# A change to a kernel

A Trainium2 kernel in raw Bass. Each change is traced through the code before it is run; then its result is given, and at the end why.

## The inputs

From the reference program:

~~~python
D_MODEL = 1024
BATCH = 1
SEQ = 128
DEPTH = 2
DEC_BATCH = 1
DEC_SEQ = 128
PAST_LEN = 128
GRID_W = 64
MIX_WIDTH = D_MODEL
HEAD_DIM = 64
ATT_WIDTH = MIX_WIDTH // 2
N_ATT_HEADS = ATT_WIDTH // HEAD_DIM
N_KV_HEADS = N_ATT_HEADS // 4
ML_WIDTH = MIX_WIDTH - ATT_WIDTH
N_ML_HEADS = 4
ML_HEAD_DIM = ML_WIDTH // N_ML_HEADS
MLSTM_CHUNK = 64
Q_BLOCK = 128
ROPE_BASE = 10000.0
N_EXPERTS = 16
N_EXPERT_GROUPS = 4
EXPERTS_PER_GROUP = N_EXPERTS // N_EXPERT_GROUPS
TOP_K = 2
D_EXPERT = 512
EPS = 1e-6
IN_WIDTHS = (ATT_WIDTH, N_KV_HEADS * HEAD_DIM, N_KV_HEADS * HEAD_DIM,
             ML_WIDTH, ML_WIDTH, ML_WIDTH, ML_WIDTH, 2 * N_ML_HEADS, 2 * N_ML_HEADS)
D_IN = sum(IN_WIDTHS)
kernel_name = 'hybrid_mlstm_gqa_grouped_moe_diffusion_step'
_drawn_inputs = setup_inputs
def setup_inputs(seed: int = 0) -> dict:
    key = jax.random.key(seed)
    ks = jax.random.split(key, 26)
    nrm = lambda k, shape, s=1.0: jax.random.normal(k, shape, jnp.float32) * s
    L = DEPTH
    return {
        'x_prompt': nrm(ks[0], (BATCH, SEQ, D_MODEL)),
        'x_sample': nrm(ks[1], (DEC_BATCH, DEC_SEQ, D_MODEL)),
        'c': nrm(ks[2], (DEC_BATCH, D_MODEL)),
        'cache_k': nrm(ks[3], (DEC_BATCH, L, PAST_LEN, N_KV_HEADS, HEAD_DIM)),
        'cache_v': nrm(ks[4], (DEC_BATCH, L, PAST_LEN, N_KV_HEADS, HEAD_DIM)),
        'state_C': nrm(ks[5], (DEC_BATCH, L, 2, N_ML_HEADS, ML_HEAD_DIM, ML_HEAD_DIM), 0.3),
        'state_n': nrm(ks[6], (DEC_BATCH, L, 2, N_ML_HEADS, ML_HEAD_DIM), 0.3),
        'state_m': nrm(ks[7], (DEC_BATCH, L, 2, N_ML_HEADS), 0.5),
        'c_ctx': nrm(ks[8], (D_MODEL,)),
        'w_mod': nrm(ks[9], (L, D_MODEL, 6 * D_MODEL), 0.5 * D_MODEL ** -0.5),
        'b_mod': nrm(ks[10], (L, 6 * D_MODEL), 0.02),
        'g_mix': 1.0 + nrm(ks[11], (L, D_MODEL), 0.1),
        'g_ffn': 1.0 + nrm(ks[12], (L, D_MODEL), 0.1),
        'w_in': nrm(ks[13], (L, D_MODEL, D_IN), D_MODEL ** -0.5),
        'b_igate': nrm(ks[14], (L, 2, N_ML_HEADS), 0.1),
        'b_fgate': jnp.linspace(3.0, 6.0, N_ML_HEADS, dtype=jnp.float32) + nrm(ks[15], (L, 2, N_ML_HEADS), 0.1),
        'g_q': 1.0 + nrm(ks[16], (L, HEAD_DIM), 0.1),
        'g_k': 1.0 + nrm(ks[17], (L, HEAD_DIM), 0.1),
        'g_mh': 1.0 + nrm(ks[18], (L, ML_WIDTH), 0.1),
        'w_out': nrm(ks[19], (L, MIX_WIDTH, D_MODEL), MIX_WIDTH ** -0.5),
        'w_router': nrm(ks[20], (D_MODEL, N_EXPERTS), D_MODEL ** -0.5),
        'b_router': nrm(ks[21], (N_EXPERTS,), 0.01),
        'w_e_gate': nrm(ks[22], (L, N_EXPERTS, D_MODEL, D_EXPERT), D_MODEL ** -0.5),
        'w_e_up': nrm(ks[23], (L, N_EXPERTS, D_MODEL, D_EXPERT), D_MODEL ** -0.5),
        'w_e_down': nrm(ks[24], (L, N_EXPERTS, D_EXPERT, D_MODEL), D_EXPERT ** -0.5),
    }
def setup_inputs(seed=0):
    import zlib
    import numpy as np
    out = dict(_drawn_inputs(seed))
    spreads = {}
    factors = {'g_q': 5.595, 'state_m': 2.681}
    for name, (base, spread) in spreads.items():
        noise = np.random.default_rng([zlib.crc32(name.encode()), seed]).standard_normal(out[name].shape)
        drawn = base * np.exp(spread * noise) if base else spread * noise
        out[name] = __import__('jax').numpy.asarray(drawn.astype(out[name].dtype))
    for name, factor in factors.items():
        out[name] = (out[name] * factor).astype(out[name].dtype)
    return out
~~~

## The kernel

This version passes the check below. Parts that the changes do not touch are left out, as marked.

~~~python
from collections import deque
from contextlib import ExitStack
import numpy as np
import concourse.bass as bass
from concourse import mybir
F32 = mybir.dt.float32
I32 = mybir.dt.int32
BF16 = mybir.dt.bfloat16
ALU = mybir.AluOpType
ACT = mybir.ActivationFunctionType
AX_X = mybir.AxisListType.X
P = 128
D = 1024
KD = D // P
DEPTH = 2
NB = 2
TOK = NB * P
GRID_W = 64
HD = 64
NQ = 8
NKV = 2
MH = 4
MD = 128
ML = MH * MD
E = 16
GROUPS = 4
F = 512
KF = F // P
EPS = 1e-6
ROPE_BASE = 10000.0
SLOTS = 32
PLACES = NB * SLOTS
PAIRS = E // 2
QUADS = E // 4
QW4 = 4 * SLOTS
MOD = 6 * D
MODC = MOD // P
QW = (NQ + NKV) * HD
# ... lines 39 to 47 left out
C_ID, C_KEEP, C_COS, C_SIN, C_IOTA, C_TIE, C_SELG, C_SELR, C_END = (
# ... lines 49 to 59 left out
    half = HD // 2
# ... lines 61 to 74 left out
SECTION_CHUNKS = {(l, s): (16 * s, 16) for l in range(DEPTH) for s in range(3)}
# ... lines 76 to 82 left out
def last_section(l):
    return later_sections(l)[-1]
# ... lines 85 to 87 left out
LATE = KD * P
# ... lines 89 to 93 left out
def bank_plan():
# ... lines 95 to 97 left out
    def put(key, bank, signalled=True):
        plan[key] = (bank, uses[bank], fulls[bank])
        uses[bank] += 1
        fulls[bank] += signalled
# ... lines 102 to 108 left out
    for l in range(DEPTH):
# ... lines 110 to 137 left out
        at = [0]
# ... lines 139 to 162 left out
            put((("logits", b), l), 4 + b)
# ... lines 164 to 175 stand in the diff
            if pair % 2 == 1 and pair < PAIRS - 1:
                for i in range(4):
                    put((("gather", pair // 2 + 1, i), l), i % 2)
# ... lines 179 to 188 stand in the diff
def weight_plan():
# ... lines 190 to 192 left out
    def put(key):
        slot = order.popleft()
        plan[key] = (slot, uses.get(slot, 0), last.get(slot))
        uses[slot] = uses.get(slot, 0) + 1
        last[slot] = key
        order.append(slot)
# ... lines 199 to 224 left out
def build(nc, t):
    banks, weights = bank_plan(), weight_plan()
    with ExitStack() as ctx:
        def sem(name):
            return ctx.enter_context(nc.semaphore(name))
        def sb(name, shape, dt=F32, where=ctx):
            return where.enter_context(nc.sbuf_tensor(name, shape, dt))
        ps = [ctx.enter_context(nc.psum_tensor(f"ps{i}", [P, 512], F32)) for i in range(8)]
        ring = sb("ring", [P, RING, KD * WB])
# ... lines 234 to 236 left out
        xT = sb("xT", [P, KD, TOK])
        cT = sb("cT", [P, KD * NB + 30])
        cols = sb("cols", [P, DEPTH, ROWS_L])
        modc = sb("modc", [P, 2, MODC, NB])
# ... lines 241 to 247 left out
        C0 = sb("C0", [P, 2 * MH, MD + 1])
# ... lines 249 to 261 left out
        zeros = sb("zeros", [P, 1], BF16)
        count_i = sb("count_i", [P, DEPTH], I32)
        hT = sb("hT", [P, KD, TOK])
        ident = cst[:, C_ID:C_ID + P]
# ... lines 266 to 292 left out
        on = qkr[:, :, 0:NQ * HD]
        inter_s = hT.ap().rearrange("p k t -> p (k t)")[:, MH * TOK:MH * TOK + 6 * (MD + 1)].rearrange("p (n d e) -> p n d e", n=3, d=2)
        with ExitStack() as experts:
# ... lines 296 to 299 left out
            ye = sb("ye", [P, NB, D], where=experts)
# ... lines 301 to 310 left out
        gpick = lists[:, 4:8, :].rearrange("p k t -> p (k t)").rearrange("p (q b c) -> p q b c", q=QUADS, b=NB)
        hidT = ex[:, :].rearrange("p (k c) -> p k c", k=KF)
        scat = lists[:, 4:8, :]
        early = ye[:, :, :].rearrange("p b d -> p (b d)")
        awr = early[:, 0:(KD * NB + 1) * E]
        lr = early[:, 512:512 + TOK]
# ... lines 317 to 326 stand in the diff
        conde = prob[:, 1280:1280 + NB * KD].rearrange("p (b k) -> p b k", b=NB)
        bank_full = [sem(f"bank_full{i}") for i in range(8)]
        bank_read = [sem(f"bank_read{i}") for i in range(8)]
        slot_landed = [sem(f"slot_landed{i}") for i in range(OVER + 1)]
        mod_read = sem("mod_read")
        dve_step, act_step = sem("dve_step"), sem("act_step")
        const_in, x_in, cond_in, rows_in, small_in = (sem(n) for n in (
            "const_in", "x_in", "cond_in", "rows_in", "small_in"))
        gate_in = sem("gate_in")
        layer_in, state_out = sem("layer_in"), sem("state_out")
# ... lines 337 to 347 stand in the diff
                "spill_turn", "spill_landed", "spill_pick", "spill_gathered", "spill_in", "spill_hidden", "spill_exp",
                "spill_silu", "spill_act", "spill_turned", "spill_cols", "spill_down", "spill_back"))
        y_out, kv_out, m0_clear, eps_set = sem("y_out"), sem("kv_out"), sem("m0_clear"), sem("eps_set")
        first_read, last_half = sem("first_read"), sem("last_half")
        front_in = [sem(f"{g}_front_in") for g in HALVED]
        sum_step, late_step = sem("sum_step"), sem("late_step")
        def full(eng, key):
            bank, _, n = banks[key]
            eng.wait_ge(bank_full[bank], n + 1)
            return ps[bank]
        def taken(eng, *keys):
            for key in keys:
                bank, n, _ = banks[key]
                eng.wait_ge(bank_read[bank], n + 1)
        def free(key):
            return bank_read[banks[key][0]]
        def mod_row(l, s):
            n = section_slots(l, s)
            return ring[:, weights["mod", l, s, n - 1][0], 0:n * P]
# ... lines 367 to 381 left out
        def slot_space(slot):
# ... lines 383 to 392 stand in the diff
            return slot_space(SPILL_SLOTS[k])
# ... lines 394 to 403 left out
        def _(sp):
# ... lines 405 to 415 left out
            def was_read(key):
                if key[0] == "mod":
                    _, ml, ms, i = key
# ... lines 419 to 421 left out
                    if ms == 1 and i < section_slots(ml, ms) - 1:
                        sp.wait_ge(sum_step, sum_steps(ml) + 2 * NB * (i + 1))
                    elif ms == 3 and i < section_slots(ml, ms) - 1:
                        pass
                    elif i < section_slots(ml, ms) - 1:
                        sp.wait_ge(mod_read, section_reads(ml, ms, i + 1))
                    else:
                        full(sp, ("modcol", ml, ms))
                elif key[0] == "out":
                    full(sp, (("mix", 2 * key[2] + 1), key[1]))
                elif key[0] == "expert":
                    expert_read(*key[1:])
                else:
                    full(sp, ((key[0], 1), key[1]))
            def load_section(l, s, *which):
                first, chunks = SECTION_CHUNKS[l, s]
# ... lines 438 to 471 left out
            for l in range(DEPTH):
# ... lines 473 to 509 left out
                with sp.If(largest(sp, l) > SLOTS):
# ... lines 511 to 514 left out
                    with sp.Fori(0, E) as e:
                        sp.wait_ge(spill_turn[l], SPILLS * e + 1)
                        for k, w in enumerate((w_gate, w_up, w_down)):
# ... lines 518 to 528 stand in the diff
            def begin(key):
                bank, n, _ = banks[key]
                if n > 0:
                    pe.wait_ge(bank_read[bank], n)
                return ps[bank]
            def done(key, ins):
                ins.then_inc(bank_full[banks[key][0]], 1)
# ... lines 536 to 543 left out
            def late_rows(l, s):
                bank = begin(("modrow", l, s)) if s == 3 else ps[banks["modrow", l, s][0]]
                pe.wait_ge(late_step, NB * KD * (l + (s == 3)))
                for b in range(NB):
                    for g in range(4):
                        mm = pe.matmul(bank[32 * g:32 * g + 32, 0:LATE // 4], latelone[:, 31 - b:63 - b],
                                       latesum[b][:, g * LATE // 4:(g + 1) * LATE // 4], start=(s == 3 and b == 0), stop=(b == NB - 1),
                                       skip_group_check=s != 3)
                if s == 3:
                    done(("modrow", l, s), mm)
            def rows_past_late(l, s, *ks):
# ... lines 555 to 557 left out
                if 0 in ks:
                    pe.matmul(bank[:, :], zeros[:, :].broadcast_to([P, P]), zeros[:, :].broadcast_to([P, 512]), start=True, stop=False,
                              skip_group_check=True)
# ... lines 561 to 599 left out
            def section_columns(l, s):
                taken(pe, ("modrow", l, s))
                bank = begin(("modcol", l, s))
                for j in range(section_slots(l, s)):
                    mm = pe.transpose(bank[:, j * P:(j + 1) * P], mod_row(l, s)[:, j * P:(j + 1) * P], ident)
                done(("modcol", l, s), mm)
# ... lines 606 to 632 left out
            def warm(key, n, width=512):
                begin(key)
                for _ in range(n):
                    pe.matmul(ps[banks[key][0]][:, 0:width], zeros[:, :].broadcast_to([P, P]), zeros[:, :].broadcast_to([P, width]), start=True, stop=True)
# ... lines 637 to 677 left out
            for l in range(DEPTH):
# ... lines 679 to 942 left out
                fill = last_section(l)
                for i in range(4):
# ... lines 945 to 958 left out
                    if i == 2 and l + 1 < DEPTH:
                        rows_past_late(*fill, *FILLER[0])
                pe.wait_ge(part_ready, l + 1)
# ... lines 962 to 967 stand in the diff
                pe.wait_ge(sdot_ready, l + 1)
# ... lines 969 to 972 left out
                for b in range(NB):
                    taken(pe, (("logits", b), l))
                    mm = pe.matmul(bank[:, b * E:(b + 1) * E], lr[:, b * P:(b + 1) * P], cst[:, C_SELR:C_SELR + E],
                                   start=False, stop=(b == NB - 1), skip_group_check=True)
                done(("router", l), mm)
# ... lines 978 to 984 stand in the diff
                    if b == 1:
                        pe.wait_ge(h_p, HP_STEPS * l + (4, 6)[half])
                    if i != 2:
                        pe.wait_ge(h_a, HA_STEPS * l + 8 + (4, 8, None, 10)[i])
                    turned_rows = bank[:, :].rearrange("p (k q) -> p q k", k=KD)
                    for k in range(4):
                        mm = pe.transpose(turned_rows[:, 16 * k:16 * k + 16, :], h2[:, 4 * half + k, b * P:(b + 1) * P],
                                          ident.rearrange("p (q k) -> p q k", k=KD))
                    done((("tok", i), l), mm)
# ... lines 994 to 1002 left out
# ... lines 1003 to 1011 stand in the diff
# ... lines 1012 to 1040 left out
                def down(p):
                    w = [landed(("expert", l, p, 4 + j)).rearrange("p (k n) -> p k n", k=KF) for j in range(2)]
                    taken(pe, (("turn", p), l))
                    for part in range(2 if p == PAIRS - 1 else 1):
# ... lines 1045 to 1047 left out
                        for half in range(2):
                            key = (("down", p, half), l)
# ... lines 1050 to 1056 stand in the diff
                            if ks[-1] == KF - 1:
                                done(key, mm)
                def sums(b, dj):
                    return ps[4 + 2 * b + dj // 4][:, (dj % 4) * P:(dj % 4 + 1) * P]
# ... lines 1061 to 1067 left out
                def scatter_pair(p, lo, hi):
                    for dj in range(lo, hi):
                        if dj % 4 == 0:
                            taken(pe, (("down", p, dj // 4), l))
                        for b in range(NB):
                            r = slice(PLACES * b, PLACES * b + PLACES)
                            mm = pe.matmul(sums(b, dj), ye[r, p % 2, dj * P:(dj + 1) * P], scat[r, p // 2, p % 2 * P:(p % 2 + 1) * P],
# ... lines 1075 to 1080 stand in the diff
                        bank = begin((("scat", q), l))
# ... lines 1082 to 1090 left out
                def clear_sums():
                    for i in range(4):
                        taken(pe, (("scat", i), l))
                        begin((("y", i), l))
                        pe.matmul(ps[4 + i][:, :], zeros[:, :].broadcast_to([P, P]), zeros[:, :].broadcast_to([P, 512]), start=True, stop=False,
                                  skip_group_check=True)
                limit = []
                def pair(p):
                    q = p // 2
# ... lines 1100 to 1107 stand in the diff
                        scatter_quad(q - 1, 0, 4)
# ... lines 1109 to 1122 stand in the diff
                taken(pe, *[(("tok", i), l) for i in range(4)])
# ... lines 1124 to 1130 left out
                def spill(e, c):
                    n = SPILLS * e + c + 1
                    pe.wait_ge(spill_pick[l], n)
                    for k in range(KD):
                        for b in range(NB):
# ... lines 1136 to 1142 stand in the diff
                    for u in range(2):
# ... lines 1144 to 1153 left out
                    pe.wait_ge(spill_cols[l], n)
# ... lines 1155 to 1183 stand in the diff
            act.preload_act_table_set("natural_log_exp_and_others")
            for l in range(DEPTH):
                act.dma_start(rowsin[0:MODC, l, :], t["b_mod"][l].rearrange("(k c) -> k c", c=P)).then_inc(rows_in, 16)
# ... lines 1187 to 1192 left out
            for r in range(4):
                b, half = r // 2, r % 2
# ... lines 1195 to 1231 left out
            for l in range(DEPTH):
# ... lines 1233 to 1369 left out
                for h in range(MH):
                    ins = act.activation(cat[:, MH + h, 0:P], bank[:, h * P:(h + 1) * P], ACT.Copy,
                                         scale=cols[:, l, A_GMH + h:A_GMH + h + 1])
# ... lines 1373 to 1399 left out
                def pick_out(q, *which):
                    for i in which:
                        key = (("gather", q, i), l)
                        bank = full(act, key)
                        act.activation(xe[:, 2 * i:2 * i + 2, :].rearrange("p k (e b s) -> p b (k e) s", e=4, b=NB),
                                       bank[:, :].rearrange("p (b n s) -> p b n s", b=NB, n=8), ACT.Copy).then_inc(free(key), 1)
                def pair(p):
                    q, a = p // 2, p % 2
# ... lines 1408 to 1418 stand in the diff
                    bank = full(act, key)
# ... lines 1420 to 1430 stand in the diff
                    if p == 1:
                        count = largest(act, l)
                with act.If(count > SLOTS):
# ... lines 1434 to 1452 stand in the diff
            dve.memset(ones[:, :], 1.0).then_inc(ones_set, 1)
            dve.memset(zeros[:, :], 0.0).then_inc(ones_set, 1)
# ... lines 1455 to 1469 left out
            def modulation_columns(l, s):
                key = ("modcol", l, s)
                bank = full(dve, key)
                first, chunks = SECTION_CHUNKS[l, s]
                parts = 2 if (l, s) == last_section(0) else 1
                n = section_slots(l, s) // parts
                for part in range(parts):
                    span = slice(first + part * chunks // parts, first + (part + 1) * chunks // parts)
                    ins = dve.tensor_tensor(modc[:, l % 2, span, :].rearrange("p (g j) b -> p g j b", g=4),
                                            bank[:, part * n * P:(part + 1) * n * P].rearrange("p (j g r) -> p g j r", j=n, g=4)[:, :, :, 0:NB],
                                            per_col(cols[:, l, span].rearrange("p (g j) -> p g j", g=4), NB), ALU.add)
                ins.then_inc(free(key), 1)
                taken(dve, key)
                if s in (0, 2):
                    which, scale, g = (0, KD, A_GMIX) if s == 0 else (1, 4 * KD, A_GFFN)
                    dve.scalar_tensor_tensor(amp[:, l % 2, which, :, :], modc[:, l % 2, scale:scale + KD, :], 1.0,
                                             per_col(cols[:, l, g:g + KD], NB), ALU.add, ALU.mult).then_inc(mod_ready, 1)
# ... lines 1487 to 1531 left out
            def residual(l, name, gate, which=range(4)):
                for i in which:
                    key = ((name, i), l)
                    bank = full(dve, key)
                    for j in range(2):
                        for b in range(NB):
                            x = xT[:, 2 * i + j, b * P:(b + 1) * P]
                            c = j * TOK + b * P
                            ins = dve.scalar_tensor_tensor(x, bank[:, c:c + P], modc[:, l % 2, gate * KD + 2 * i + j, b:b + 1],
# ... lines 1541 to 1547 stand in the diff
                        dj, c = 4 * (i % 2) + j, i // 2
                        x = xT[:, dj, c * P:(c + 1) * P]
                        ins = dve.scalar_tensor_tensor(x, bank[:, j * P:(j + 1) * P], modc[:, l % 2, 5 * KD + dj, c:c + 1], x,
                                                       ALU.mult, ALU.add)
                    ins.then_inc(free(key), 1)
            for l in range(DEPTH):
# ... lines 1554 to 1845 left out
                step(dve.tensor_tensor(r(R_W), r(R_E), r(R_MASK), ALU.mult))
# ... lines 1847 to 1853 stand in the diff
                dve.tensor_copy(count_i[:, l:l + 1], r(R_X, 8, 9)).then_inc(free(key), 1)
                def pair(p):
                    n = 3 * PAIRS * l
                    dve.wait_ge(silu_exp, p + (PAIRS * l + 1))
# ... lines 1858 to 1860 left out
                    dve.wait_ge(silu_step, 3 * p + (n + 2))
                    dve.tensor_tensor(ex[:, :], full(dve, (("gate", p), l))[:, :], ex[:, :], ALU.mult).then_inc(silu_step, 1)
                    dve.wait_ge(silu_step, 3 * p + (n + 3))
                    dve.sem_inc(free((("gate", p), l)), 1)
# ... lines 1865 to 1880 stand in the diff
                        count = largest(dve, l)
                def spill(e, c):
# ... lines 1883 to 1890 left out
                    dve.wait_ge(spill_silu[l], m + 1)
                    for b in range(NB):
                        one = rt[:, R_G, bass.ds(e + b * E, 1)].broadcast_to([P, SLOTS])
                        ins = dve.tensor_tensor(sgate[:, b, :], spick[:, b, :], one, ALU.mult)
# ... lines 1895 to 1901 stand in the diff
                    dve.wait_ge(spill_silu[l], m + 3)
                    dve.reciprocal(some, some).then_inc(spill_silu[l], 1)
                    dve.wait_ge(spill_silu[l], m + 4)
                    dve.tensor_tensor(some, ps[2][0:PLACES, :], some, ALU.mult).then_inc(spill_silu[l], 1)
                    dve.wait_ge(spill_silu[l], m + 5)
                    dve.tensor_tensor(hid[0:PLACES, :, :].rearrange("p k q -> p q k"), ps[3][0:PLACES, :].rearrange("p (q k) -> p q k", k=KF),
                                      some.rearrange("p (q k) -> p q k", k=KF), ALU.mult).then_inc(spill_act[l], 1)
# ... lines 1909 to 1928 stand in the diff
                pool.dma_start(C0[:, :, 0:MD], t["state_C"][0, l].rearrange("a h d e -> d (a h) e")).then_inc(layer_in, 16)
# ... lines 1930 to 1955 left out
            for l in range(DEPTH):
# ... lines 1957 to 1976 left out
                taken(pool, (("C", MH - 1), l))
# ... lines 1978 to 1983 stand in the diff
                for k in range(6):
                    pool.tensor_scalar(h2[:, k, P:2 * P], sq2[:, k, P:2 * P], amp[:, l % 2, 1, k, 1:2],
                                       modc[:, l % 2, 3 * KD + k, 1:2], ALU.mult, ALU.add).then_inc(h_p, 1)
# ... lines 1987 to 1994 left out
                for h in range(2):
                    one = pick[:, 1, :, :].rearrange("p (q h e) c -> p q h e c", h=2, e=2)[:, :, 1 - h]
                    g = rt[:, R_G, E:2 * E].rearrange("p (q h e) -> p q h e", h=2, e=2)[:, :, 1 - h]
                    ins = pool.tensor_tensor(gpick[:, :, 1, h * PLACES:(h + 1) * PLACES].rearrange("p q (e c) -> p q e c", e=2),
                                             one, per_col(g, SLOTS), ALU.mult)
                ins.then_inc(gpick_ready, 1)
# ... lines 2001 to 2009 stand in the diff
        "b_router", "w_e_gate", "w_e_up", "w_e_down"]
_OUTS = [("y_prompt", (1, P, D)), ("y_sample", (1, P, D)), ("new_cache_k", (1, DEPTH, P, NKV, HD)),
# ... lines 2012 to 2027 left out
~~~

## The check

Each version is built for the chip and then run in the instruction-level simulator with its race detector on. The run must end, and the outputs must be finite and agree with the reference within bounds. A version can fail by a data race, a semaphore race, a deadlock, NaN or inf, wrong values, a read of memory that it has not written, or a refusal by the build. The simulator fills memory that was never written with NaN and refuses most reads of bytes that still belong to an earlier tile. The race detector takes semaphore waits and drains, with what follows from them, as order. Queue order serves between TensorE's matmuls and transposes, except in the row-tile case below; on another engine it does not order a compute instruction's write after an earlier compute instruction's read, whatever the distance. It also counts as data races, when nothing orders them, two engines on one PSUM bank and 32-partition quadrant, reads included; two matmuls from different row tiles of one tiling mode into one bank and quadrant; and two Pool instructions in which different Q7 cores both read or both write the same 16 partitions, the cores being counted from each operand's start partition. A wait on an engine's compute instruction covers its earlier compute instructions. Most reads of SBUF or PSUM bytes last written under another tensor's name are refused, padding included.

## Change 1, to the kernel above

~~~diff
--- before.py
+++ after.py
@@ -164,12 +164,17 @@
         turn("router")
         for i in range(4):
             turn(("tok", i))
+        if l + 1 == DEPTH:
+            put((("y", 0), l), 4)
+            put((("y", 1), l), 5)
         put(("pos", l), 6)
-        put(("count", l), 5)
+        if l + 1 == DEPTH:
+            put(("gt2", l), 6)
+        put(("count", l), 5 + l)
         for i, bank in enumerate((0, 3, 1, 2)):
             put((("gather", 0, i), l), bank)
-        for i in range(4):
-            put((("scat", i), l), 4 + i)
+        for i in range(4 if l + 1 < DEPTH else 2):
+            put((("scat", i), l), 4 + i + 2 * l)
         for pair in range(PAIRS):
             put((("gate", pair), l), 1)
             put((("up", pair), l), 2)
@@ -179,10 +184,8 @@
             put((("turn", pair), l), 3)
             put((("down", pair, 0), l), 3)
             put((("down", pair, 1), l), 2)
-        for i in range(4):
+        for i in range(4) if l + 1 < DEPTH else (2, 3):
             put((("y", i), l), 4 + i)
-    for r in range(4):
-        put(("out", r), r)
     return plan
 PROJ = {"mk": (1280, 512), "mq": (768, 512), "mv": (1792, 512), "aq": (0, 512), "akv": (512, 256),
         "mo": (2304, 512)}
@@ -317,10 +320,10 @@
         cmpa = early[:, 768:768 + P].rearrange("p (n i j) -> p n i j", i=4, j=4)
         late = lists[:, 0:4, :].rearrange("p k t -> p (k t)")
         spick, sgate = (late[:, c:c + PLACES].rearrange("p (b c) -> p b c", b=NB) for c in (0, PLACES))
-        sscat = late[0:PLACES, 128:128 + P]
+        sscat = late[:, 128:128 + P]
         shid = late[:, 384:384 + KF * PLACES].rearrange("p (k c) -> p k c", k=KF)
         xtok = ring[:, RING - 1, 0:NB * D].rearrange("p (b d) -> p b d", b=NB)
-        gated = hT[:, :, 0:P]
+        gt2 = C0[:, :, :].rearrange("p g e -> p (g e)")[:, 0:D]
         otok = sq2[:, :, :].rearrange("p k t -> p (k t)").rearrange("p (b d) -> p b d", b=NB)
         rowsin = prob[0:ROWS_L, 0:DEPTH * P].rearrange("p (l c) -> p l c", l=DEPTH)
         condr = prob[:, 1024:1024 + NB * KD].rearrange("p (b k) -> p b k", b=NB)
@@ -337,11 +340,11 @@
         names = ("ones_set cond_exp cond_silu mod_ready square_a square_v xr_ready h_a h_v h_p gate_plus awr_ready sdot_ready log1p scan_diff scan_exp "
                  "decay_exp decay_ready qk_sq qk_ssq qk_rstd qk_ready score_max kw_ready "
                  "head_rstd ml_ready head_sum part_ready c0_ready logit_max logit_exp mask_ready pick_ready gates_ready "
-                 "gpick_ready silu_exp silu_step gated_ready").split()
+                 "gpick_ready silu_exp silu_step gt2_bias").split()
         (ones_set, cond_exp, cond_silu, mod_ready, square_a, square_v, xr_ready, h_a, h_v, h_p, gate_plus, awr_ready, sdot_ready, log1p, scan_diff, scan_exp,
          decay_exp, decay_ready, qk_sq, qk_ssq, qk_rstd, qk_ready, score_max, kw_ready,
          head_rstd, ml_ready, head_sum, part_ready, c0_ready, logit_max, logit_exp, mask_ready, pick_ready, gates_ready,
-         gpick_ready, silu_exp, silu_step, gated_ready) = (sem(n) for n in names)
+         gpick_ready, silu_exp, silu_step, gt2_bias) = (sem(n) for n in names)
         (spill_turn, spill_landed, spill_pick, spill_gathered, spill_in, spill_hidden, spill_exp, spill_silu,
          spill_act, spill_turned, spill_cols, spill_down, spill_back) = (
             [sem(f"{n}{l}") for l in range(DEPTH)] for n in (
@@ -383,10 +386,13 @@
             if slot < RING:
                 return ring[:, slot, :]
             return over[:, :] if slot == OVER else beside[:, slot - RING, :]
-        def turned(p):
-            return p % 2 if p < PAIRS - 2 else 0
-        def out_rows(p):
-            if p < PAIRS - 2:
+        def turned(l, p):
+            return p % 2 if l + 1 < DEPTH and p < PAIRS - 2 else 0
+        def spilled(l, b):
+            first = (SLOTS if l + 1 < DEPTH else PLACES) * b
+            return slice(first, first + SLOTS)
+        def out_rows(l, p):
+            if l + 1 < DEPTH and p < PAIRS - 2:
                 return (slice(0, 64), p % 2), (slice(64, P), 1 - p % 2)
             return ((slice(0, P), p % 2),)
         def spill_weights(k):
@@ -518,11 +524,10 @@
                             sp.dma_start(spill_weights(k).rearrange("p (k n) -> p k n", k=(KD, KD, KF)[k]),
                                          w[l, e]).then_inc(spill_landed[l], 16)
                     sp.wait_ge(spill_turn[l], SPILLS * E + 1)
-            for b, name in enumerate(("y_prompt", "y_sample")):
-                for half in range(2):
-                    taken(sp, ("out", 2 * b + half))
-                    c = slice(half * 512, half * 512 + 512)
-                    sp.dma_start(t[name][0][:, c], otok[:, b, c]).then_inc(y_out, 16)
+            for b, half in ((0, 0), (1, 0), (1, 1)):
+                taken(sp, (("y", 2 * b + half), DEPTH - 1))
+                c = slice(half * 512, half * 512 + 512)
+                sp.dma_start(t[("y_prompt", "y_sample")[b]][0][:, c], otok[:, b, c]).then_inc(y_out, 16)
             sp.wait_ge(y_out, 16 * 2 * NB)
         @block.tensor
         def _(pe):
@@ -962,6 +967,25 @@
                 norm_sums(("ssq2", l), sq2, squares_before(l, 1), (0,), True, False)
                 raw_logits(l, 3)
                 norm_sums(("ssq2", l), sq2, squares_before(l, 1), (6, 7), False, True)
+                def own_rows(b):
+                    for half in range(2):
+                        bank = begin((("y", 2 * b + half), l))
+                        pe.matmul(bank[:, :], zeros[:, :].broadcast_to([P, P]), zeros[:, :].broadcast_to([P, 512]), start=True, stop=False,
+                                  skip_group_check=True)
+                        for k in range(4):
+                            pe.matmul(bank[:, k * P:(k + 1) * P], xT[:, 4 * half + k, b * P:(b + 1) * P], ident, start=False, stop=False,
+                                      skip_group_check=True)
+                def gate_over_places():
+                    taken(pe, ("modrow", l, 3))
+                    for half, key in enumerate((("modcol", l, 3), ("gt2", l))):
+                        bank = begin(key)
+                        for g in range(2 * half, 2 * half + 2):
+                            c = (g - 2 * half) * LATE // 4
+                            for b in range(NB):
+                                mm = pe.matmul(bank[PLACES * b:PLACES * b + PLACES, c:c + LATE // 4],
+                                               ident[:, 32 * g + b:32 * g + b + 1].broadcast_to([P, PLACES]),
+                                               mod_row(l, 3)[:, 0:LATE // 4], start=True, stop=True)
+                        done(key, mm)
                 bank = begin(("router", l))
                 pe.matmul(bank[:, 0:2 * E], zeros[:, :].broadcast_to([P, P]), zeros[:, :].broadcast_to([P, 2 * E]), start=True, stop=False,
                           skip_group_check=True)
@@ -978,7 +1002,7 @@
                 if l + 1 < DEPTH:
                     rows_past_late(*fill, *FILLER[1])
                 else:
-                    warm((("tok", 0), l), 9)
+                    own_rows(0)
                 def token_rows(i):
                     b, half = i // 2, i % 2
                     bank = begin((("tok", i), l))
@@ -1003,9 +1027,13 @@
                 pe.matmul(bank[:, 0:E], keep[:, 0, :], m[0], start=True, stop=True)
                 done(("pos", l), pe.matmul(bank[:, E:2 * E], keep[:, 0, :], m[1], start=True, stop=True))
                 token_rows(2)
-                section_columns(*fill)
-                token_rows(3)
-                warm((("scat", 0), l), 3)
+                if l + 1 < DEPTH:
+                    section_columns(*fill)
+                    token_rows(3)
+                    warm((("scat", 0), l), 3)
+                else:
+                    token_rows(3)
+                    gate_over_places()
                 def gather(q, *which):
                     for i in which:
                         bank = begin((("gather", q, i), l))
@@ -1050,7 +1078,7 @@
                             bank = begin(key) if part == 0 else ps[banks[key][0]]
                             for k in ks:
                                 for g in range(4):
-                                    j, b = g % 2, (g // 2 + turned(p)) % 2
+                                    j, b = g % 2, (g // 2 + turned(l, p)) % 2
                                     c = j * PLACES + b * SLOTS
                                     mm = pe.matmul(bank[32 * g:32 * g + 32, :], hidT[:, k, c:c + SLOTS],
                                                    w[j][:, k, half * 512:(half + 1) * 512], start=(k == 0), stop=(k == KF - 1))
@@ -1075,6 +1103,25 @@
                                            start=False, stop=False, skip_group_check=True)
                             if p == PAIRS - 1 and dj % 4 == 3:
                                 done((("y", 2 * b + dj // 4), l), mm)
+                def scatter_rows(p, half):
+                    taken(pe, (("down", p, half), l))
+                    for b in range(NB):
+                        r = slice(PLACES * b, PLACES * b + PLACES)
+                        mm = pe.matmul(ps[4 + 2 * b + half][:, :], scat[r, p // 2, p % 2 * P:(p % 2 + 1) * P],
+                                       ye[r, p % 2, half * 512:(half + 1) * 512], start=False, stop=False, skip_group_check=True)
+                        if p == PAIRS - 1:
+                            done((("y", 2 * b + half), l), mm)
+                def scatter_maps_by_pair():
+                    pe.wait_ge(gpick_ready, l + 1)
+                    for i in range(2):
+                        bank = begin((("scat", i), l))
+                        for q in (2 * i, 2 * i + 1):
+                            for j in range(2):
+                                for b in range(NB):
+                                    c, at = (j + b) % 2 * PLACES, (q - 2 * i) * TOK + j * P
+                                    mm = pe.matmul(bank[PLACES * b:PLACES * b + PLACES, at:at + P],
+                                                   gpick[:, q, b, c:c + PLACES], ident, start=True, stop=True)
+                        done((("scat", i), l), mm)
                 def scatter_maps():
                     pe.wait_ge(gpick_ready, l + 1)
                     for q in range(QUADS):
@@ -1100,8 +1147,12 @@
                     refill = p % 2 == 1 and q + 1 < QUADS
                     into_hidden(p, 0)
                     into_hidden(p, 1)
-                    if p == 0:
+                    if p == 0 and l + 1 == DEPTH:
+                        scatter_maps_by_pair()
+                    elif p == 0:
                         scatter_maps()
+                    elif l + 1 == DEPTH:
+                        scatter_rows(p - 1, 0)
                     elif p == PAIRS - 1:
                         scatter_pair(p - 1, 0, 4)
                     elif p % 2 == 0:
@@ -1109,14 +1160,19 @@
                     if refill:
                         gather(q + 1, 0, 1)
                     turn_hidden(p)
-                    if p == PAIRS - 1:
+                    if p > 0 and l + 1 == DEPTH:
+                        scatter_rows(p - 1, 1)
+                    elif p == PAIRS - 1:
                         scatter_pair(p - 1, 4, KD)
                     elif p % 2 == 0 and p > 0:
                         scatter_quad(q - 1, 4, KD)
                     if refill:
                         gather(q + 1, 2, 3)
                     if p == 0:
-                        clear_sums()
+                        if l + 1 < DEPTH:
+                            clear_sums()
+                        else:
+                            own_rows(1)
                         limit.append(largest(pe, l))
                     down(p)
                 pe.wait_ge(pick_ready, 2 * l + 1)
@@ -1136,7 +1192,7 @@
                             at = k * PLACES + b * SLOTS
                             pe.matmul(ps[0][:, at:at + SLOTS], htok[:, b, k, :], spick[:, b, :], start=True, stop=True)
                     for b in range(NB):
-                        mm = pe.matmul(ps[1][SLOTS * b:SLOTS * b + SLOTS, 0:P], sgate[:, b, :], ident, start=True, stop=True)
+                        mm = pe.matmul(ps[1][spilled(l, b), 0:P], sgate[:, b, :], ident, start=True, stop=True)
                     mm.then_inc(spill_gathered[l], 1)
                     pe.wait_ge(spill_in[l], n)
                     pe.wait_ge(spill_landed[l], 48 * e + 48)
@@ -1155,29 +1211,34 @@
                     w = spill_weights(2).rearrange("p (k n) -> p k n", k=KF)
                     for half in range(2):
                         for k in range(KF):
-                            mm = pe.matmul(ps[half][0:PLACES, :], shid[:, k, :], w[:, k, half * 512:(half + 1) * 512],
-                                           start=(k == 0), stop=(k == KF - 1))
+                            for b in range(NB):
+                                mm = pe.matmul(ps[half][spilled(l, b), :], shid[:, k, SLOTS * b:SLOTS * b + SLOTS],
+                                               w[:, k, half * 512:(half + 1) * 512], start=(k == 0), stop=(k == KF - 1))
                     mm.then_inc(spill_down[l], 1)
                     pe.wait_ge(spill_back[l], n)
-                    for dj in range(KD):
-                        for b in range(NB):
-                            r = slice(SLOTS * b, SLOTS * b + SLOTS)
-                            mm = pe.matmul(sums(b, dj), ye[r, 0, dj * P:(dj + 1) * P], sscat[r, :],
-                                           start=False, stop=False, skip_group_check=True)
+                    if l + 1 < DEPTH:
+                        for dj in range(KD):
+                            for b in range(NB):
+                                r = spilled(l, b)
+                                mm = pe.matmul(sums(b, dj), ye[r, 0, dj * P:(dj + 1) * P], sscat[r, :],
+                                               start=False, stop=False, skip_group_check=True)
+                    else:
+                        for half in range(2):
+                            for b in range(NB):
+                                r = spilled(l, b)
+                                mm = pe.matmul(ps[4 + 2 * b + half][:, :], sscat[r, :], ye[r, 0, half * 512:(half + 1) * 512],
+                                               start=False, stop=False, skip_group_check=True)
                     mm.then_inc(spill_turn[l], 1)
                 with pe.If(limit[0] > SLOTS):
                     taken(pe, (("down", PAIRS - 1, 0), l), (("down", PAIRS - 1, 1), l))
                     with pe.Fori(0, E) as e:
                         with pe.Fori(0, SPILLS) as c:
                             spill(e, c)
-                scatter_pair(PAIRS - 1, 0, KD)
-            for r in range(4):
-                b, half = r // 2, r % 2
-                taken(pe, (("y", 2 * b + half), DEPTH - 1))
-                bank = begin(("out", r))
-                for k in range(4):
-                    mm = pe.transpose(bank[:, k * P:(k + 1) * P], xT[:, 4 * half + k, b * P:(b + 1) * P], ident)
-                done(("out", r), mm)
+                if l + 1 < DEPTH:
+                    scatter_pair(PAIRS - 1, 0, KD)
+                else:
+                    scatter_rows(PAIRS - 1, 0)
+                    scatter_rows(PAIRS - 1, 1)
         @block.scalar
         def _(act):
             note, settle, step = stepper(act, act_step)
@@ -1408,11 +1469,15 @@
                     refill = a == 1 and q + 1 < QUADS
                     bank = full(act, (("gate", p), l))
                     act.activation(ex[:, :], bank[:, :], ACT.Exp, scale=-1.0).then_inc(silu_exp, 1)
-                    if p == 0:
+                    if p == 0 and l + 1 < DEPTH:
                         for i in (0, 2):
                             key = (("scat", i), l)
                             bank = full(act, key)
                             act.activation(scat[:, i, :], bank[:, 0:TOK], ACT.Copy).then_inc(free(key), 1)
+                    elif p == 0:
+                        key = (("scat", 0), l)
+                        bank = full(act, key)
+                        act.activation(scat[:, 0:2, :], bank[:, :].rearrange("p (q c) -> p q c", q=2), ACT.Copy).then_inc(free(key), 1)
                     if refill:
                         pick_out(q + 1, 0, 1)
                     key = (("turn", p), l)
@@ -1420,11 +1485,12 @@
                     act.activation(ex[:, :], bank[:, :], ACT.Copy).then_inc(free(key), 1)
                     if refill:
                         pick_out(q + 1, 2, 3)
-                    key = (("down", p, 0), l)
-                    bank = full(act, key)
-                    for r, plane in out_rows(p):
-                        ins = act.activation(ye[r, plane, 0:512], bank[r, :], ACT.Copy)
-                    ins.then_inc(free(key), 1)
+                    if l + 1 < DEPTH:
+                        key = (("down", p, 0), l)
+                        bank = full(act, key)
+                        for r, plane in out_rows(l, p):
+                            ins = act.activation(ye[r, plane, 0:512], bank[r, :], ACT.Copy)
+                        ins.then_inc(free(key), 1)
                 pick_out(0, 0, 1, 2, 3)
                 for p in range(PAIRS):
                     pair(p)
@@ -1434,19 +1500,13 @@
                     with act.Fori(1, SPILLS * E + 1) as n:
                         act.wait_ge(spill_hidden[l], n)
                         act.activation(ex[0:PLACES, :], ps[2][0:PLACES, :], ACT.Exp, scale=-1.0).then_inc(spill_exp[l], 1)
-            taken(act, ("modcol", *last_section(DEPTH - 1)))
             for half in range(2):
-                key = (("y", 2 + half), DEPTH - 1)
+                c = slice(half * 512, half * 512 + 512)
+                key = (("y", half), DEPTH - 1)
                 bank = full(act, key)
-                for j in range(4):
-                    dj = 4 * half + j
-                    ins = act.activation(gated[:, dj, :], bank[:, j * P:(j + 1) * P], ACT.Copy,
-                                         scale=modc[:, (DEPTH - 1) % 2, 5 * KD + dj, 1:2])
-                ins.then_inc(gated_ready, 1)
-            for r in (0, 1, 3):
-                c = slice(r % 2 * 512, r % 2 * 512 + 512)
-                bank = full(act, ("out", r))
-                act.activation(otok[:, r // 2, c], bank[:, :], ACT.Copy).then_inc(free(("out", r)), 1)
+                act.activation(otok[:, 0, c], bank[:, :], ACT.Copy).then_inc(free(key), 1)
+            taken(act, (("y", 1), DEPTH - 1))
+            act.dma_start(t["y_prompt"][0][:, 512:1024], otok[:, 0, 512:1024]).then_inc(y_out, 16)
         @block.vector
         def _(dve):
             note, settle, step = stepper(dve, dve_step)
@@ -1541,7 +1601,7 @@
                                                            x, ALU.mult, ALU.add)
                     ins.then_inc(free(key), 1)
             def add_experts(l):
-                for i in range(4) if l + 1 < DEPTH else (0, 1):
+                for i in range(4):
                     key = (("y", i), l)
                     bank = full(dve, key)
                     for j in range(4):
@@ -1847,7 +1907,14 @@
                 step(dve.tensor_reduce(r(R_X, 6, 8), beb(R_W), AX_X, ALU.add))
                 step(dve.reciprocal(r(R_X, 6, 8), r(R_X, 6, 8)))
                 dve.tensor_tensor(beb(R_G), beb(R_W), per_col(r(R_X, 6, 8), E), ALU.mult).then_inc(gates_ready, 1)
-                modulation_columns(*last_section(l))
+                if l + 1 < DEPTH:
+                    modulation_columns(*last_section(l))
+                else:
+                    dve.wait_ge(gt2_bias, 16)
+                    for half, key in enumerate((("modcol", l, 3), ("gt2", l))):
+                        c = slice(half * 512, half * 512 + 512)
+                        dve.tensor_tensor(gt2[:, c], full(dve, key)[:, :], gt2[:, c], ALU.add).then_inc(free(key), 1)
+                    taken(dve, ("modcol", l, 3), ("gt2", l))
                 key = ("count", l)
                 bank = full(dve, key)
                 step(dve.tensor_reduce(r(R_X, 8, 9), bank[:, 0:2 * E], AX_X, ALU.max))
@@ -1865,16 +1932,26 @@
                     key = (("up", p), l)
                     bank = full(dve, key)
                     dve.tensor_tensor(hid[:, :, :].rearrange("p k q -> p (k q)"), bank[:, :], ex[:, :], ALU.mult).then_inc(free(key), 1)
-                    if p == 0:
+                    if p == 0 and l + 1 < DEPTH:
                         for i in (1, 3):
                             key = (("scat", i), l)
                             bank = full(dve, key)
                             dve.tensor_copy(scat[:, i, :], bank[:, 0:TOK]).then_inc(free(key), 1)
-                    key = (("down", p, 1), l)
-                    bank = full(dve, key)
-                    for r, plane in out_rows(p):
-                        ins = dve.tensor_copy(ye[r, plane, 512:1024], bank[r, :])
-                    ins.then_inc(free(key), 1)
+                    elif p == 0:
+                        key = (("scat", 1), l)
+                        bank = full(dve, key)
+                        dve.tensor_copy(scat[:, 2:4, :], bank[:, :].rearrange("p (q c) -> p q c", q=2)).then_inc(free(key), 1)
+                    if l + 1 < DEPTH:
+                        key = (("down", p, 1), l)
+                        bank = full(dve, key)
+                        for r, plane in out_rows(l, p):
+                            ins = dve.tensor_copy(ye[r, plane, 512:1024], bank[r, :])
+                        ins.then_inc(free(key), 1)
+                    else:
+                        for half in range(2):
+                            key, c = (("down", p, half), l), slice(half * 512, half * 512 + 512)
+                            bank = full(dve, key)
+                            dve.tensor_tensor(ye[:, p % 2, c], bank[:, :], gt2[:, c], ALU.mult).then_inc(free(key), 1)
                 for p in range(PAIRS):
                     pair(p)
                     if p == 1:
@@ -1895,7 +1972,9 @@
                     ins.then_inc(spill_pick[l], 1)
                     dve.wait_ge(spill_gathered[l], n)
                     dve.tensor_copy(xe[:, 0:2, :].rearrange("p k c -> p (k c)"), ps[0][:, :]).then_inc(spill_silu[l], 1)
-                    dve.tensor_copy(sscat, ps[1][0:PLACES, 0:P]).then_inc(spill_in[l], 1)
+                    for b in range(NB):
+                        ins = dve.tensor_copy(sscat[spilled(l, b), :], ps[1][spilled(l, b), 0:P])
+                    ins.then_inc(spill_in[l], 1)
                     some = ex[0:PLACES, :]
                     dve.wait_ge(spill_exp[l], n)
                     dve.tensor_scalar(some, some, 1.0, None, ALU.add).then_inc(spill_silu[l], 1)
@@ -1909,20 +1988,27 @@
                     dve.wait_ge(spill_turned[l], n)
                     dve.tensor_copy(shid[:, :, :].rearrange("p k c -> p (k c)"), ps[1][:, 0:KF * PLACES]).then_inc(spill_cols[l], 1)
                     dve.wait_ge(spill_down[l], n)
-                    dve.tensor_copy(ye[0:PLACES, 0, 0:512], ps[0][0:PLACES, :]).then_inc(spill_silu[l], 1)
-                    dve.tensor_copy(ye[0:PLACES, 0, 512:1024], ps[1][0:PLACES, :]).then_inc(spill_back[l], 1)
+                    for half, moved in enumerate((spill_silu[l], spill_back[l])):
+                        c = slice(half * 512, half * 512 + 512)
+                        for b in range(NB):
+                            r = spilled(l, b)
+                            if l + 1 < DEPTH:
+                                ins = dve.tensor_copy(ye[r, 0, c], ps[half][r, :])
+                            else:
+                                ins = dve.tensor_tensor(ye[r, 0, c], ps[half][r, :], gt2[r, c], ALU.mult)
+                        ins.then_inc(moved, 1)
                 with dve.If(count > SLOTS):
                     dve.sem_inc(spill_turn[l], 1)
                     with dve.Fori(0, E) as e:
                         with dve.Fori(0, SPILLS) as c:
                             spill(e, c)
                     dve.wait_ge(spill_turn[l], SPILLS * E + 1)
-                add_experts(l)
-            dve.wait_ge(gated_ready, 2)
-            x = xT[:, 4:8, P:2 * P]
-            dve.tensor_tensor(x, x, gated[:, 4:8, :], ALU.add).then_inc(free((("y", 3), DEPTH - 1)), 1)
-            bank = full(dve, ("out", 2))
-            dve.tensor_copy(otok[:, 1, 0:512], bank[:, :]).then_inc(free(("out", 2)), 1)
+                if l + 1 < DEPTH:
+                    add_experts(l)
+            for half in range(2):
+                key, c = (("y", 2 + half), DEPTH - 1), slice(half * 512, half * 512 + 512)
+                bank = full(dve, key)
+                dve.tensor_copy(otok[:, 1, c], bank[:, :]).then_inc(free(key), 1)
         @block.gpsimd
         def _(pool):
             def layer_loads(l):
@@ -1978,6 +2064,8 @@
                 pool.dma_start(t["new_state_C"][0, l].rearrange("a h d e -> d (a h) e"), Cn[:, :, 0:MD]).then_inc(state_out, 16)
                 taken(pool, ("nT", l))
                 pool.dma_start(t["new_state_n"][0, l].rearrange("a h c -> (a h) c"), nst[:, :]).then_inc(state_out, 16)
+                if l + 1 == DEPTH:
+                    pool.dma_start(gt2, t["b_mod"][l, 5 * D:6 * D].partition_broadcast(P)).then_inc(gt2_bias, 16)
                 pool.wait_ge(state_out, 16 * STATE_OUTS * (l + 1))
                 pool.wait_ge(mod_ready, 2 * l + 3)
                 pool.wait_ge(xr_ready, XR_STEPS * l + 6)
@@ -2001,9 +2089,6 @@
                 if l + 1 < DEPTH:
                     full(pool, (("y", 3), l))
                     layer_loads(l + 1)
-            pool.wait_ge(gated_ready, 1)
-            x = xT[:, 0:4, P:2 * P]
-            pool.tensor_tensor(x, x, gated[:, 0:4, :], ALU.add).then_inc(free((("y", 2), DEPTH - 1)), 1)
             pool.wait_ge(kv_out, 32 * DEPTH)
 _INS = ["x_prompt", "x_sample", "c", "cache_k", "cache_v", "state_C", "state_n", "state_m", "c_ctx", "w_mod",
         "b_mod", "g_mix", "g_ffn", "w_in", "b_igate", "b_fgate", "g_q", "g_k", "g_mh", "w_out", "w_router",
~~~

### Trace

1. The hunks, in order.
- `bank_plan`: in layer 1 y0 and y1 go to banks 4 and 5 early, `gt2` to 6 after `pos`, `count` to 6, two `scat` to 6 and 7, then y2 and y3 to 6 and 7. The `out` keys go.
- Names: `sscat` spans all partitions, `gated` goes, and `gt2` is the first 1024 floats of each partition of `C0`. `gated_ready` becomes `gt2_bias`.
- Helpers: `turned(l, p)`, `spilled(l, b)` and `out_rows(l, p)`.
- SP: three output DMAs, with a fourth on ACT.
- PE: `own_rows`, `gate_over_places`, `scatter_rows` and `scatter_maps_by_pair`; the spill rows change and the final transposes go.
- ACT: one `scat` copy, no `down` copy in layer 1, and y0/y1 copied to `otok`.
- DVE: gate rows added into `gt2`, `down` multiplied by `gt2`, the spill changed, and y2/y3 copied out.
- Pool: a bias DMA into `gt2`; the gated add goes.

2. Size and shape of `gt2`. `C0` holds 8 × 129 = 1032 floats per partition, so `[:, 0:D]` fits. The DMA broadcasts 1024 bias values over 128 partitions and adds 16. DVE waits `gt2_bias` at 16, and there is one such DMA. The earlier readers of `C0` stand in left-out lines. Pool has passed `taken(pool, (("C", MH - 1), l))` and `taken(pool, ("nT", l))` before issuing. The rest of that order cannot be settled from the print.

3. Does `gate_over_places` compute the right rows? `LATE // 4` = 256. `late_rows` puts batch b, columns 256g to 256g+255, at row 32g+b. The stationary operand is column 32g+b of `ident` repeated 64 times, so each output row PLACES*b+i equals row 32g+b of `mod_row`. Half 0 takes g = 0 and 1 at columns 0 and 256; half 1 takes g = 2 and 3. The other rows of `mod_row` are multiplied by zero, and `late_rows` fills all 32 rows of each group g, so they were written. A second `start=True` at column 256 clears bits but not data, as the Trainium skill's PSUM page says, and each result is a single matmul. Values are right.

4. Banks of layer 1. `own_rows(0)` begins y0 on bank 4 and y1 on 5, whose previous users include the `logits`. The banks that `turn` gives to `tok` are left out. `gt2` on 6 waits for the read of `pos`. `count` on 6 waits for the read of `gt2`, and DVE does that read before it asks for `count`. The issue place of `count` on PE is not printed; after `gate_over_places` it closes. `scat` 0 and 1 are read by ACT and DVE in pair 0 before `own_rows(1)` needs banks 6 and 7, so no cycle shows.

5. Scatter maps. `gpick` and `scat` are the same bytes, `lists[:, 4:8, :]`. Bank i is signalled after q = 2i and 2i+1 are both read, and the copy overwrites exactly planes 2i and 2i+1. For b = 1 pair j lies at (j+1)%2*64, which matches `gpick[:, :, 1, h*PLACES...]` filled from half 1-h. This is consistent.

6. Pair loop. With `turned` 0, rows 0–63 of `down` belong to b = 0 and 64–127 to b = 1, which is how `gt2` is laid out. p = 0: DVE multiplies both halves into plane 0. p = 1: PE does `scatter_rows(0, 0)` after `taken` of down(0,0), then half 1 after the turn. p = 2: DVE overwrites plane 0 only after down(2) is full, which lies after `scatter_rows(0, ·)` on the PE queue. p = 7: two closing `scatter_rows` signal y0 to y3 once each. One PSUM tensor input per `tensor_tensor` is legal.

7. Outputs. SP starts three DMAs and ACT one, giving 64, which equals `16 * 2 * NB`. ACT takes y1 before its DMA. The spill places 32 rows at partitions 0 and 64, within `gt2` and `sscat`. These close.

8. Life of the operand of `gate_over_places`. `mod_row(1, 3)` is in the ring slot of `weights["mod", 1, 3, n-1]`, and SP reloads ring slots for the experts. Which wait protects the row? `was_read` for a `mod` key with i = n-1 falls to:
`full(sp, ("modcol", ml, ms))`.
Formerly `section_columns` signalled `modcol` on its last transpose, so that wait covered all reads of the row.

9. Now `done(key, mm)` stands inside the loop over `("modcol", l, 3)` and `("gt2", l)`. Half 0 issues four matmuls (g = 0, 1; b = 0, 1) and raises `bank_full` of the `modcol` bank. Half 1 then runs `begin(("gt2", l))`, which may wait for `pos`, and reads `mod_row(l, 3)[:, 0:LATE // 4]` four more times. SP's wait is met after the fourth of eight reads. A wait on an engine's compute instruction covers its earlier compute instructions, not its later ones, so SP's DMA into that slot is unordered with the four matmuls of half 1.

10. Is the slot reloaded, and could another wait cover it? `put` pops a slot, records `last`, and appends it, so slots rotate. Layer 1's experts need six loads a pair over eight pairs, after section 3. The load that replaces this slot names the `mod` key as last user. Loads ahead of it in SP's queue replace keys older than that, whose reads are before the gate step. Nothing printed makes SP wait on `gt2`'s full. Lines 419 to 421 are left out and could add a wait; they sit ahead of the branch, and the `else` for i = n-1 would be needless if they covered it. The diff touches none of `was_read`.

11. Could time hide it? The detector goes by semaphore order, not by distance, so a DMA landing after the reads would still be reported. Were it to land early, the gate columns 512 to 1023 would be wrong as well, but the race comes first.

12. Weighing. The algebra of gate, maps and rows agrees, the counts agree, and no deadlock shows. The open fault is the expert load into `mod_row`'s ring slot, ordered only after the first half of the gate matmuls. It should be met on every schedule, unless an unseen line orders it. The unseen readers of `C0` are a lesser doubt of the same class. The forecast is a data race.

Verdict before the run: it fails with a data race (chance of passing: 22 in 100).

### Result

The version failed with a data race.

~~~text
RaceCondition: Single-core race (core 0)
WRITE(ring) without proper synchronization with prior op READ(ring) which is PE instruction #1989, but this WRITE is only synchronized with PE instructions through #1985. The current op is SDMA packets on HWDGE queue of SP (qSPDynamicHW) engines 0,1,2,3,4,5,6,7,8,9,10,11,12,13,14,15 (#107 on engine 0).
Prior Instruction I-3141 :  PE Matmult out=[dt.float32@ps6_set+33024:[[512, 64], [1, 256]]] in=[dt.float32@ring_set+8192:[[28672, 128], [1, 256]], dt.float32@cst_set+97:[[800, 128], [0, 64]]] start_tensor_calc=True stop_tensor_calc=True tile_size=(128, 64) tile_position=(0, 64)  update:S[bank_full6]++1
Current Instruction I-301 :  SP DMACopy wait:S[bank_full7]>=17 out=[dt.float32@ring_set+8192:[[28672, 128], [2048, 2], [1, 2048]]] in=[dt.float32@in_w_e_up_set+9439232:[[4096, 128], [524288, 2], [1, 2048]]] queue=qSPDynamicHW mode=Copy oob_is_err=True cce_op=AluOpType.bypass single_packet=False ant_dge_precooked=True  update:S[slot_landed2]+=16
~~~

## Trying a fix

Steps 8 to 10 found it: SP's expert load waits `bank_full7>=17`, the `modcol` count, which covers PE only through #1985. Matmul #1989, updating `bank_full6`, is the last of `gt2`'s four `mod_row` reads. Issuing `gt2` first makes the existing `modcol` signal cover all eight reads.

~~~diff
--- before.py
+++ after.py
@@ -978,5 +978,5 @@
                 def gate_over_places():
                     taken(pe, ("modrow", l, 3))
-                    for half, key in enumerate((("modcol", l, 3), ("gt2", l))):
+                    for half, key in ((1, ("gt2", l)), (0, ("modcol", l, 3))):
                         bank = begin(key)
                         for g in range(2 * half, 2 * half + 2):
~~~

PE now reads the row for `gt2` first and raises `modcol` after the eighth read, so SP's unchanged wait covers every read. The half numbers keep columns and banks paired. The counts per bank stay the same, and DVE waits for both banks anyway. No new cycle shows, since `gt2` waits only for the read of `pos`. The remaining doubt is a fault behind this one: unseen readers of `C0`, or the pair loop and spill path. Chance of passing: 77 in 100.

The patched version passed the check.

The run confirms that `modcol`, raised after all eight reads, orders SP's load, and that the patched version passes; it was not run on a chip. This cures the fault. The first `modcol` matmul now also waits for the read of `pos`, and DVE's first add into `gt2` waits for both groups, so that overlap is given up. SP's guard could have been mended instead, by naming `gt2` for this section.

## Why change 1 failed

The rule is the check's: a wait on an engine's compute instruction covers its earlier compute instructions, not later ones. Before the change `section_columns` signalled `modcol` on its last transpose, after every read of the row. A chip is open to the same harm, since the Trainium skill's architecture page says engines synchronise only through semaphores: a load landing early would give wrong gate columns from 512 up. How often it lands early is not run.

The trace in hindsight. Steps 8 and 9 decided it, and they hold: the slot's guard is `modcol`, met after "the fourth of eight reads".

Step 10 leaned on unprinted lines for "six loads a pair" and for what the lines ahead of the branch might add. The message settles the part that matters: it says that the write is "only synchronized with PE instructions through #1985", so nothing unseen ordered it.

Steps 2 and 12 left open the earlier readers of `C0`, and step 4 the place of `count` on PE. The patched version keeps both pieces of code and the simulator accepted them, so neither was a fault under this check; that says nothing about a chip.

To carry over. When one signalled read of a buffer is split into two signalled groups, look up every wait that used the old signal as permission to overwrite the buffer, and check that what each of them waits for still covers the reads of both groups, whether by one signal raised after all of them or by a further wait.
